# A change to a kernel

A Trainium2 kernel in Tile. Each change is traced through the code before it is run; then its result is given, and at the end why.

## The inputs

From the reference program:

~~~python
D_MODEL = 1024
BATCH = 1
SEQ = 512
DEPTH = 1
CHUNK = 64
GMLP_GROUPS = 8
GMLP_GROUP_DIM = 64
GMLP_WIDTH = GMLP_GROUPS * GMLP_GROUP_DIM
GMLP_BLOCK = 128
DIFF_HEADS = 8
DIFF_QK_DIM = 64
DIFF_V_DIM = 2 * DIFF_QK_DIM
DIFF_QK_WIDTH = DIFF_HEADS * 2 * DIFF_QK_DIM
DIFF_WIDTH = DIFF_HEADS * DIFF_V_DIM
Q_BLOCK = 128
N_GROUPS = 4
EXPERTS_PER_GROUP = 8
N_EXPERTS = N_GROUPS * EXPERTS_PER_GROUP
EXPERT_TOPK = 2
EXPERT_HIDDEN = 512
DISPATCH_BLOCK = 256
ALPHA = (2.0 * DEPTH) ** 0.25
BETA = (8.0 * DEPTH) ** -0.25
LN_EPS = 1e-5
RMS_EPS = 1e-5
OFF_U = 0
OFF_V = OFF_U + GMLP_WIDTH
OFF_Q = OFF_V + GMLP_WIDTH
OFF_K = OFF_Q + DIFF_QK_WIDTH
OFF_VAL = OFF_K + DIFF_QK_WIDTH
OFF_GA = OFF_VAL + DIFF_WIDTH
OFF_GB = OFF_GA + D_MODEL
IN_WIDTH = OFF_GB + D_MODEL
kernel_name = 'hybrid_gmlp_diffattn_hmoe_deepnorm'
~~~

The reference program's inputs, by name, type and shape:

~~~text
x: float32 [1, 512, 1024]
w_in: float32 [1, 1024, 6144]
b_in: float32 [1, 6144]
sg_ln_g: float32 [1, 512]
sg_ln_b: float32 [1, 512]
sg_w: float32 [1, 8, 128, 128]
sg_b: float32 [1, 8, 128]
w_branch_a: float32 [1, 512, 1024]
lam_q1: float32 [1, 64]
lam_k1: float32 [1, 64]
lam_q2: float32 [1, 64]
lam_k2: float32 [1, 64]
subln_g: float32 [1, 128]
w_branch_b: float32 [1, 1024, 1024]
w_out: float32 [1, 1024, 1024]
ln1_g: float32 [1, 1024]
ln1_b: float32 [1, 1024]
w_group: float32 [1, 1024, 4]
b_group: float32 [1, 4]
w_expert: float32 [1, 1024, 32]
b_expert: float32 [1, 32]
w_gate: float32 [1, 32, 1024, 512]
w_up: float32 [1, 32, 1024, 512]
w_down: float32 [1, 32, 512, 1024]
ln2_g: float32 [1, 1024]
ln2_b: float32 [1, 1024]
~~~

## The kernel

This version passes the check below. Parts that the changes do not touch are left out, as marked.

~~~python
import math
from contextlib import ExitStack
import concourse.bass as bass
import concourse.tile as tile
from concourse import mybir
from concourse.bass import ds
from concourse._compat import with_exitstack
F32 = mybir.dt.float32
F32R = mybir.dt.float32r
BF = mybir.dt.bfloat16
F16 = mybir.dt.float16
I32 = mybir.dt.int32
# ... lines 13 to 17 left out
T = 512
D = 1024
NT = 4
HEADS = 8
E = 32
FF = 512
# ... lines 24 to 31 left out
OFF_Q, OFF_K, OFF_VAL, OFF_GA, OFF_GB = 1024, 2048, 3072, 4096, 5120
# ... lines 33 to 35 left out
def hybrid_block(ctx: ExitStack, tc: tile.TileContext, x, w_in, b_in, sg_ln_g, sg_ln_b, sg_w, sg_b,
                 w_branch_a, lam_q1, lam_k1, lam_q2, lam_k2, subln_g, w_branch_b, w_out,
# ... lines 38 to 41 left out
    V, S, G, P = nc.vector, nc.scalar, nc.gpsimd, nc.tensor
    psum = ctx.enter_context(tc.tile_pool(name="psum", bufs=1, space=PS))
    def bank(tag):
        return psum.tile([128, 512], F32, name="ps_" + tag, tag=tag, bufs=4)
# ... lines 46 to 48 left out
    const = ctx.enter_context(tc.tile_pool(name="const", bufs=1, side="left"))
    ident = const.tile([128, 128], F32, name="ident")
    G.memset(ident, 0.0)
    G.affine_select(out=ident, in_=ident, pattern=[[-1, 128]], compare_op=OP.not_equal, fill=1.0,
                    base=0, channel_multiplier=1)
    eps_c = const.tile([128, 1], F32, name="eps_c")
    G.memset(eps_c, EPS)
    def bcast(pool, src, off, n, name, **kw):
        t = pool.tile([128, n], F32, name=name, **kw)
        G.dma_start(t, dram(src, off, [[0, 128], [1, n]]))
        return t
    RS = const.tile([128, NT, E], F32, name="RS")
    O1 = const.tile([128, NT, E], F32, name="O1")
# ... lines 62 to 64 left out
    big = mkpool(ctx, "big", "right")
    def slot(tag, dtype=F32, shape=(128, 4, 512)):
# ... lines 67 to 73 left out
        elif tag[0] == "S":
# ... lines 75 to 78 left out
    def split(src, hi, lo):
        S.copy(hi, src)
        V.tensor_sub(lo, src, hi.bitcast(F32))
    wcount = [0]
    def wunit(parts, nsplit=3):
        return wsplit(wload(parts), nsplit)
    def wload(parts):
        raw = big.tile([128, 2, 512], F32, name="wraw", tag="raw", bufs=2)
        c = 0
        for src, row0, ld, col0, n in parts:
            nc.sync.dma_start(raw[:, :, c:c + n], dram(src, row0 * ld + col0, [[ld, 128], [128 * ld, 2], [1, n]]))
            c += n
        return raw
    def wsplit(raw, nsplit=3):
        w = slot(f"W{wcount[0] % nsplit}", F32R, [128, 2] + list(raw.shape[1:]))
        wcount[0] += 1
        split(raw, w[:, 0], w[:, 1])
        return w[:, 0], w[:, 1]
    def mm3(o, lh, ll, rh, rl, first, last):
        P.matmul(o, lhsT=lh, rhs=rh, start=first, stop=False)
        P.matmul(o, lhsT=lh, rhs=rl, start=False, stop=False)
        P.matmul(o, lhsT=ll, rhs=rh, start=False, stop=last)
    for i in range(2):
        big.tile([128, 2, 512], F32, name="wraw", tag="raw", bufs=2)
    W_ = [slot(f"W{i}", F32R) for i in range(3)]
    X = [slot(f"X{i}", F32R) for i in range(4)]
    O = [slot(f"O{i}") for i in range(4)]
    xT = [(X[d // 2][:, 2 * (d % 2)], X[d // 2][:, 2 * (d % 2) + 1]) for d in range(8)]
    oT = []
# ... lines 108 to 111 left out
    def transpose_x(d, xs):
        pt = bank("w")
        for t in range(NT):
            P.transpose(pt[:, t * 128:(t + 1) * 128], xs[:, t], ident)
        split(pt, *xT[d])
# ... lines 117 to 127 left out
    G.iota(dist, pattern=[[-1, 512]], base=384, channel_multiplier=1, allow_small_or_imprecise_dtypes=True)
    S.activation(dist, dist, AF.Abs)
# ... lines 130 to 137 left out
    bcol = const.tile([128, 49], F32, name="bcol")
    sub8 = const.tile([128, 1], F32, name="sub8")
    def bias_columns():
        pb = bank("w")
        P.transpose(pb[:, :49], brow, ident[:49, :49])
        V.tensor_copy(bcol, pb[:, :49])
        V.tensor_scalar(sub8, bcol[:, 48:49], 1.0 - LAM_INIT, None, op0=OP.mult)
# ... lines 145 to 147 left out
    for i, src in enumerate((lam_q1, lam_k1, lam_q2, lam_k2)):
        G.dma_start(lq[:, i, :], dram(src, 0, [[0, 128], [1, 64]]))
    def lambda_value():
# ... lines 151 to 154 left out
        S.activation(lexp, lsum, AF.Exp)
        V.tensor_scalar(lam, lexp[:, 0:1], lexp[:, 1:2], LAM_INIT, op0=OP.subtract, op1=OP.add)
    unit_list = []
    for u in range(4):
        for k2 in range(4):
            unit_list.append([(w_in, k2 * 256, 6144, OFF_Q + u * 256, 256), (w_in, k2 * 256, 6144, OFF_K + u * 256, 256)])
        unit_list += [u * 8 + k4 for k4 in range(2)]
    for part in (1, 0):
        unit_list += [[(w_in, k2 * 256, 6144, part * 512, 512)] for k2 in range(4)]
    uraw, usplit = {}, {}
    def unit_load(i):
        if i >= len(unit_list) or i in uraw:
            return
        parts = unit_list[i]
        if isinstance(parts, int):
            u, k4 = divmod(parts, 8)
            uraw[i] = big.tile([128, 4, 256], F32, name="wraw", tag="raw", bufs=2)
            nc.sync.dma_start(uraw[i], dram(w_in, k4 * 512 * 6144 + OFF_VAL + u * 256,
                                            [[6144, 128], [128 * 6144, 4], [1, 256]]))
        else:
            uraw[i] = wload(parts)
    steps = []
    def later(n, *fs):
        while len(steps) < n:
            steps.append([])
        steps[n - 1] += fs
    def step():
        if steps:
            for f in steps.pop(0):
                f()
    def unit_hi(i):
        w = slot(f"W{wcount[0] % 3}", F32R, [128, 2] + list(uraw[i].shape[1:]))
        wcount[0] += 1
        S.copy(w[:, 0], uraw[i])
# ... lines 189 to 196 left out
    def project_qk(u):
        acc = [bank("acc") for _ in range(4)]
        xs = {}
        for k2 in range(4):
            i = 6 * u + k2
            if u == 0:
                if k2 == 0:
# ... lines 204 to 211 left out
                if k2 < 2:
                    xs.update({d: load_x(d) for d in range(2 * k2 + 4, 2 * k2 + 6)})
                if k2 < 3:
                    unit_load(k2 + 2)
                    for d in range(2 * k2 + 2, 2 * k2 + 4):
                        transpose_x(d, xs[d])
                if k2 == 2:
                    bias_columns()
            hi, lo = unit(i)
            for c in range(4):
                for kk in range(2):
                    k = 2 * k2 + kk
                    cs = slice(c * 128, (c + 1) * 128)
                    mm3(acc[c], hi[:, kk, cs], lo[:, kk, cs], xT[k][0], xT[k][1], k == 0, k == 7)
                if k2 == 3:
                    take_qk(u, c, acc[c])
                step()
    qk = {}
    def take_qk(u, c, ps):
# ... lines 231 to 235 left out
        hi = qp.tile([128, T], F32R, name="qh" if c < 2 else "kh", bufs=2)
        lo = qp.tile([128, T], F32R, name="ql", bufs=2) if c < 2 else kl
        b = bcol[:, 8 * (1 + c // 2) + h:8 * (1 + c // 2) + h + 1]
        S.activation(hi, ps, AF.Identity, bias=b)
        V.scalar_tensor_tensor(lo, ps, b, hi.bitcast(F32), op0=OP.add, op1=OP.subtract)
        if c < 2:
            moves = ((QS[0:64, 0], hi[0:64]), (QS[64:128, 0], lo[0:64]),
                     (QS[64:128, 1], hi[64:128]), (QS[0:64, 1], lo[64:128]))
        else:
            moves = ((K1[0:64, 0], hi[0:64]), (K1[64:128, 0], hi[0:64]),
                     (K1[0:64, 1], hi[64:128]), (K1[64:128, 1], hi[64:128]))
        for dst, src in moves:
            nc.sync.dma_start(dst.bitcast(F32), src.bitcast(F32))
    def project_v(u):
# ... lines 250 to 252 left out
        raw = [bank("acc") for _ in range(2)]
        for k4 in range(2):
            hi, lo = unit(6 * u + 4 + k4)
            for t in range(NT):
                ts = slice(t * 128, (t + 1) * 128)
                o = raw[t // 2][:, (t % 2) * 256:(t % 2) * 256 + 256]
                for kk in range(4):
                    k = 4 * k4 + kk
                    st = k == 0 and t % 2 == 0
                    P.matmul(o, lhsT=xT[k][0][:, ts], rhs=hi[:, kk], start=st, stop=False, skip_group_check=True)
                    P.matmul(o, lhsT=xT[k][0][:, ts], rhs=lo[:, kk], start=False, stop=False, skip_group_check=True)
                    P.matmul(o, lhsT=xT[k][1][:, ts], rhs=hi[:, kk], start=False, stop=k == 7, skip_group_check=True)
                if k4 == 1 and t % 2:
                    t2 = t // 2
                    vf = qp.tile([128, 2, 256], F32, name="vf", bufs=1)
                    V.tensor_tensor(vf, raw[t2].rearrange("p (t c) -> p t c", t=2),
                                    bv[:, None, :].to_broadcast([128, 2, 256]), op=OP.add)
                    later(1, lambda vf=vf, d=slice(2 * t2, 2 * t2 + 2): split(vf, vh[:, d], vl[:, d]))
# ... lines 271 to 273 left out
    def head_bias(h):
        if h < HEADS:
            biases[h] = ap.tile([128, 512], F32, name="bias", tag="bias")
            G.tensor_scalar(biases[h], dist, -8.0 * 2.0 ** -(h + 1), None, op0=OP.mult)
    o32 = []
    def head_steps(base, h, QS, K1, kl, vh, vl, at_once=False):
# ... lines 280 to 282 left out
        def scores(qt):
            nk = 128 * (qt + 1)
            nm = max(nk, 256)
            qs = slice(qt * 128, (qt + 1) * 128)
            sp = [bank("w"), bank("w")]
            for c in range(2):
                P.matmul(sp[c][:, :nm], lhsT=QS[:, c, qs], rhs=K1[:, c, :nm], start=True, stop=False)
                half = slice(c * 64, c * 64 + 64)
# ... lines 291 to 296 left out
        def exps(qt):
            for c in range(2):
                j = qt * 2 + c
                S.activation(ee[qt][c], ee[qt][c], AF.Exp, bias=small["nmx"][:, j:j + 1], scale=-1.0,
                             accum_out=small["sm"][:, j:j + 1])
        def weights(qt):
            j, ra = slice(qt * 2, qt * 2 + 2), small["ra"]
            V.reciprocal(ra[:, j], small["sm"][:, j])
            V.tensor_scalar(ra[:, qt * 2 + 1:qt * 2 + 2], ra[:, qt * 2 + 1:qt * 2 + 2], lam, -1.0, op0=OP.mult, op1=OP.mult)
        def scale(qt):
            ra = small["ra"]
            S.activation(ee[qt][1], ee[qt][1], AF.Copy, scale=ra[:, qt * 2 + 1:qt * 2 + 2])
# ... lines 309 to 311 left out
        def transposed(g):
            pt = bank("w")
# ... lines 314 to 317 left out
            for i, (qt, kt) in enumerate(blocks):
                P.transpose(pt[:, i * 128:(i + 1) * 128], ee[qt][0][:, kt * 128:(kt + 1) * 128], ident)
# ... lines 320 to 323 left out
        def values():
            small["po"] = po = bank("w")
            vs = slice((h % 2) * 128, (h % 2) * 128 + 128)
            plan = ((0, 0, 0, 512), (1, 1, 0, 384), (2, 2, 256, 256), (3, 2, 0, 256))
            for kt, g, c0, n in plan:
                for i, (l, r) in enumerate(((vh, 0), (vh, 1), (vl, 0))):
                    P.matmul(po[:, 512 - n:], lhsT=l[:, kt, vs], rhs=aT[g][r][:, c0:c0 + n],
                             start=kt == 0 and i == 0, stop=kt == 3 and i == 2)
        def finish_head():
            o32.append(O[2 + h // 4][:, h % 4])
            S.copy(o32[h], small["po"])
# ... lines 335 to 347 left out
        for i, qt in enumerate((3, 2, 1, 0)):
            plan += [(i + n, f(g, qt)) for n, g in ((4, differ), (3, scale), (2, weights), (1, exps))]
        for i, g in enumerate((2, 1, 0)):
# ... lines 351 to 354 left out
    def mean_squares(o32):
        pm = bank("w")
        for r in range(2):
            sq = [ap.tile([128, T], F32, name="sq", tag=tag) for tag in ("e30", "e31", "bias", "sq")]
            for c in range(4):
                S.activation(sq[c], o32[4 * r + c], AF.Square)
# ... lines 361 to 364 left out
    def sublayer_norm(o32, pm):
# ... lines 366 to 379 left out
        S.activation(rinv[:, 0], pm, AF.Sqrt, bias=eps_c)
        V.reciprocal(rinv[:, 0], rinv[:, 0])
        S.copy(rms, rinv[:, 0])
        S.activation(rinv[:, 1], rms.bitcast(F32), AF.Copy, scale=low[:, 0:1])
        V.scalar_tensor_tensor(rms, rinv[:, 0], low[:, 1:2], rinv[:, 1], op0=OP.mult, op1=OP.add)
        on = []
        for h in range(HEADS):
            pb = bank("w")
            P.matmul(pb, lhsT=hsel[:, h], rhs=rms, start=True, stop=True)
            on.append(gp.tile([128, T], F32, name="on", bufs=2))
            V.scalar_tensor_tensor(on[h], o32[h], sub8, pb, op0=OP.mult, op1=OP.mult)
            if h % 2:
                O[h // 2] = slot(f"O{h // 2}", F32R)
                for i in range(2):
                    oT.append((O[h // 2][:, 2 * i], O[h // 2][:, 2 * i + 1]))
                    split(on[h - 1 + i], *oT[-1])
    with tc.manual_schedule():
        head_bias(0)
        for u in range(4):
            project_qk(u)
            if u == 0:
                lambda_value()
            vh, vl = project_v(u)
            if u < 3:
                for j in range(2):
                    head_steps(12 * j, 2 * u + j, *qk.pop(2 * u + j), vh, vl)
            else:
                head_steps(0, 6, *qk.pop(6), vh, vl)
    def project_uv(part, dst, manual):
        if part == 0:
            ms.append(mean_squares(o32))
        acc = [bank("acc") for _ in range(NT)]
        buv = bcast(gp1, b_in, part * 512, 512, "buv")
        for k2 in range(4):
            hi, lo = unit(24 + 4 * (1 - part) + k2)
            for t in range(NT):
                ts = slice(t * 128, (t + 1) * 128)
                for kk in range(2):
                    k = 2 * k2 + kk
                    mm3(acc[t], xT[k][0][:, ts], xT[k][1][:, ts], hi[:, kk], lo[:, kk], k == 0, k == 7)
                step()
        for t in range(NT):
            V.tensor_tensor(dst[:, t], acc[t], buv, op=OP.add)
            S.activation(dst[:, t], dst[:, t], AF.Gelu)
    ms = []
    with tc.manual_schedule():
        project_uv(1, vv, True)
        while steps:
            step()
# ... lines 429 to 435 stand in the diff
    zT = [(Z[f // 2][:, 2 * (f % 2)], Z[f // 2][:, 2 * (f % 2) + 1]) for f in range(4)]
    slot("E0")
    gm = ExitStack()
    gp = mkpool(gm, "gp", "left")
    sublayer_norm(o32, pm)
    if "oT" in dbg:
        for h in range(HEADS):
            nc.sync.dma_start(dbg["oT"][h], oT[h][0].bitcast(F32))
            nc.sync.dma_start(dbg["oTl"][h], oT[h][1].bitcast(F32))
    sgg = bcast(gp, sg_ln_g, 0, 512, "sgg")
    sgb = bcast(gp, sg_ln_b, 0, 512, "sgb")
    bsr = gp.tile([8, 128], F32, name="bsr")
    G.dma_start(bsr, sg_b[0])
    pb = bank("w")
    P.transpose(pb[:, :8], bsr, ident[:8, :8])
    bs = gp.tile([128, 8], F32, name="bs")
    V.tensor_copy(bs, pb[:, :8])
    wsr = gp.tile([128, 8, 128], F32, name="wsr")
    nc.sync.dma_start(wsr, sg_w[0].rearrange("g t s -> t g s"))
    G.memset(wsr[0:64, :, 64:128], 0.0)
    wsT = []
    for g in range(2):
        pt = bank("w")
        for i in range(4):
            P.transpose(pt[:, i * 128:(i + 1) * 128], wsr[:, 4 * g + i, :], ident)
        th = gp.tile([128, 4, 128], F32R, name=f"wsh{g}")
        tl = gp.tile([128, 4, 128], F32R, name=f"wsl{g}")
        split(pt.rearrange("p (a b) -> p a b", a=4), th, tl)
        wsT.append((th, tl))
    vvh = gp.tile([128, NT, 512], F32R, name="vvh")
    vvl = gp.tile([128, NT, 512], F32R, name="vvl")
    def norm_stats(pool, src, nchunk, name):
        st = pool.tile([128, nchunk, 6], F32, name=name + "st", bufs=2)
        for i in range(nchunk):
            V.bn_stats(st[:, i], src[:, i * 512:(i + 1) * 512])
        return norm_finish(pool, st, name)
    def norm_finish(pool, st, name):
        mv = pool.tile([128, 2], F32, name=name + "mv", bufs=2)
        V.bn_aggr(mv, st)
        rstd = pool.tile([128, 1], F32, name=name + "rstd", bufs=2)
        S.activation(rstd, mv[:, 1:2], AF.Sqrt, bias=eps_c)
        V.reciprocal(rstd, rstd)
        return mv[:, 0:1], rstd
    for t in range(NT):
        mean, rstd = norm_stats(gp, vv[:, t], 1, "sg")
# ... lines 481 to 483 left out
    for g in range(8):
        pm = bank("w")
        gs = slice(g * 64, (g + 1) * 64)
        po = pm[:, :256].rearrange("p (n c) -> p n c", n=4)
        mm3(po, wsT[g // 4][0][:, g % 4], wsT[g // 4][1][:, g % 4], vvh[:, :, gs], vvl[:, :, gs], True, True)
        V.scalar_tensor_tensor(vv[:, :, gs], po, bs[:, g:g + 1], uu[:, :, gs], op0=OP.add, op1=OP.mult)
    for f in range(4):
        pt = bank("w")
        for t in range(NT):
            P.transpose(pt[:, t * 128:(t + 1) * 128], vv[:, t, f * 128:(f + 1) * 128], ident)
        split(pt, *zT[f])
    if "zT" in dbg:
        for f in range(4):
            nc.sync.dma_start(dbg["zT"][f], zT[f][0].bitcast(F32))
            nc.sync.dma_start(dbg["zTl"][f], zT[f][1].bitcast(F32))
# ... lines 499 to 504 left out
    S_ = [slot(f"S{i}", F32R) for i in range(4)]
# ... lines 506 to 512 left out
    rp1 = mkpool(p4, "rp1", "left")
    rz = mkpool(p4, "rz", "left")
    def big4(i, name, shape=(128, 2, T)):
        return (rp1 if i else rp0).tile(list(shape), F32, name=name, tag=f"t{i}")
    big4(0, "part")
    LA = rq.tile([128, NT, 40], F32, name="LA")
    M8 = rq.tile([128, NT, 2, 8], F32, name="M8")
    wb = rq.tile([128, NT, E], F32, name="wb")
    gx = rq.tile([128, NT, 8], F32, name="gx")
    gw = rq.tile([128, 3, NT], F32, name="gw")
    G.memset(LA, -BIG)
    ring = ["E0", "E1", "E2", "O0", "O1", "O2", "O3", "Z0", "Z1", "X0", "X1", "X2", "X3", "S0", "S1"]
    chunks = {}
    NP = E // 2
    order = [(p, c) for p in range(NP - 2) for c in range(12)]
    for cs in ((0, 8), (8, 10), (10, 12)):
        order += [(p, c) for p in (NP - 2, NP - 1) for c in range(*cs)]
    where = {pc: i for i, pc in enumerate(order)}
    def chunk_load(dst, i, kk):
        p, c = order[i]
        if c < 8:
            src = dram((w_gate, w_up)[c // 4], (2 * p * D + 256 * (c % 4) + 128 * kk) * FF,
                       [[FF, 128], [D * FF, 2], [1, FF]])
        elif p < NP - 1 or c < 10:
            src = dram(w_down, (2 * p * FF + 256 * (c % 2) + 128 * kk) * D + 512 * ((c - 8) // 2),
                       [[D, 128], [FF * D, 2], [1, 512]])
        else:
            for j in range(2):
                nc.sync.dma_start(dst[:, j].rearrange("p (k c) -> p k c", k=4),
                                  dram(w_down, (2 * p + j) * FF * D + 512 + 256 * (c - 10) + 128 * kk,
                                       [[D, 128], [128 * D, 4], [1, 128]]))
            return
        nc.sync.dma_start(dst, src)
    held = {}
    def halves(tag):
        if tag not in held:
            if tag == "raw":
                held[tag] = [big.tile([128, 2, 512], F32, name="craw", tag="raw", bufs=2) for _ in range(2)]
            else:
                c = slot(tag, F32, (128, 2, 2, 512))
                held[tag] = [c[:, kk] for kk in range(2)]
        return held[tag]
    def load_chunks(i0, i1):
        for i in range(i0, min(i1, 12 * (E // 2))):
            if i not in chunks:
                chunks[i] = halves(ring[i % len(ring)])
                for kk in range(2):
                    chunk_load(chunks[i][kk], i, kk)
    def chunk(p, r, j, k):
        return chunks[where[p, r + k // 2]][k % 2][:, j]
    stream = [None]
    def load_unit(parts):
        raw = wload(parts)
        if stream[0] is not None:
            if 9 <= stream[0] < 19:
                load_chunks(stream[0] - 6, stream[0] - 5)
            stream[0] += 1
        return raw
    def fm_product(src, ld, col0, kt, rhs, tag, units=()):
        acc = [bank(tag) for _ in range(4)]
        for k2 in range(kt // 2):
            hi, lo = units[k2] if k2 < len(units) else wsplit(load_unit([(src, k2 * 256, ld, col0, 512)]))
            for c in range(4):
                cs = slice(c * 128, (c + 1) * 128)
                for kk in range(2):
                    k = 2 * k2 + kk
                    mm3(acc[c], hi[:, kk, cs], lo[:, kk, cs], rhs[k][0], rhs[k][1], k == 0, k == kt - 1)
        return acc
    desc = const.tile([128, 32], F32, name="desc")
    G.iota(desc, pattern=[[-1, 32]], base=32, channel_multiplier=0, allow_small_or_imprecise_dtypes=True)
    eid = const.tile([128, E], F32, name="eid")
    G.iota(eid, pattern=[[1, E]], base=0, channel_multiplier=0, allow_small_or_imprecise_dtypes=True)
    grp = const.tile([128, E], F32, name="grp")
    G.iota(grp.rearrange("p (g e) -> p g e", g=4), pattern=[[1, 4], [0, 8]], base=0, channel_multiplier=0,
           allow_small_or_imprecise_dtypes=True)
    io1 = const.tile([128, CAP], F32, name="io1")
    G.iota(io1, pattern=[[1, CAP]], base=1, channel_multiplier=0, allow_small_or_imprecise_dtypes=True)
    ones_b = const.tile([128, 128], BF, name="ones_b")
    G.memset(ones_b, 1.0)
    tri = const.tile([128, 128], BF, name="tri")
    G.affine_select(out=tri, in_=ones_b, pattern=[[1, 128]], compare_op=OP.is_gt, fill=0.0, base=0,
                    channel_multiplier=-1)
    sel = const.tile([128, NT, E], BF, name="sel")
    identb = const.tile([128, 128], F16, name="identb")
    V.tensor_copy(identb, ident)
    aux = const.tile([128, NT, E // 2, 8], F16, name="aux")
    for t in range(NT):
        G.memset(aux[:, t, :, 1], float(128 * t))
    G.iota(aux[:, :, :, 0], pattern=[[0, NT], [0, E // 2]], base=1, channel_multiplier=1,
           allow_small_or_imprecise_dtypes=True)
    wr = rz.tile([128, 8, 100], F32, name="wr")
    G.memset(wr, 0.0)
    nc.sync.dma_start(wr[:, :, 32:36], dram(w_group, 0, [[4, 128], [512, 8], [1, 4]]))
    nc.sync.dma_start(wr[:, :, 0:32], dram(w_expert, 0, [[32, 128], [128 * 32, 8], [1, 32]]))
    tmp = big4(2, "tmp")[:, 0]
    gbr, ones_f, br = tmp[0:16, 0:128], tmp[:, 128:256], tmp[:, 256:292]
    G.dma_start(gbr[0:8], dram(ln1_g, 0, [[128, 8], [1, 128]]))
    G.dma_start(gbr[8:16], dram(ln1_b, 0, [[128, 8], [1, 128]]))
    G.dma_start(br[:, 32:36], dram(b_group, 0, [[0, 128], [1, 4]]))
    G.dma_start(br[:, 0:32], dram(b_expert, 0, [[0, 128], [1, 32]]))
    rs_, rc_ = rq.tile([128, 36], F32, name="rs"), rq.tile([128, 36], F32, name="rc")
    gbc = const.tile([128, 3, 8], F32, name="gbc")
    def fold_router():
        pgb = bank("acc")
        P.transpose(pgb[:, :16], gbr, ident[:16, :16])
        V.tensor_copy(gbc[:, 0], pgb[:, 0:8])
        V.tensor_scalar(gbc[:, 1], gbc[:, 0], 1.0 / HSCALE, None, op0=OP.mult)
        V.tensor_copy(gbc[:, 2], pgb[:, 8:16])
        V.tensor_tensor(wr[:, :, 64:100], wr[:, :, 0:36], gbc[:, 2, :, None].to_broadcast([128, 8, 36]), op=OP.mult)
        V.tensor_tensor(wr[:, :, 0:36], wr[:, :, 0:36], gbc[:, 0, :, None].to_broadcast([128, 8, 36]), op=OP.mult)
        G.memset(ones_f, 1.0)
        psc = bank("acc")
        for d in range(8):
            P.matmul(psc[:, :100], lhsT=ones_f, rhs=wr[:, d], start=d == 0, stop=d == 7)
        V.tensor_copy(rs_, psc[:, 0:36])
        V.tensor_add(rc_, psc[:, 64:100], br)
    for n in range(2):
        if n == 1:
            stream[0] = 0
            load_chunks(0, 3)
            for t in range(NT):
                nc.sync.dma_start(h[t], x[0, t * 128:(t + 1) * 128, :])
        part = [big4(c, f"part{c}") for c in range(2)]
        pc = [part[c // 2][:, c % 2] for c in range(4)]
        gate = fm_product(w_in, 6144, OFF_GB + n * 512, 8, xT, "acc", () if n else gate_units)
        for c in range(4):
            S.activation(pc[c], gate[c], AF.Sigmoid, bias=bcol[:, 40 + 4 * n + c:41 + 4 * n + c])
# ... lines 640 to 647 stand in the diff
        for c in range(4):
            sg = sgt[:, c % 2]
            S.activation(sg, gate[c], AF.Sigmoid, bias=bcol[:, 32 + 4 * n + c:33 + 4 * n + c])
# ... lines 651 to 656 stand in the diff
    lg = [lgb0[:, 0], mv.tile([128, 512], F32, name="lg1", tag="ohT")]
    lb = [lgb0[:, 1], mv.tile([128, 512], F32, name="lb1", tag="tok1")]
    for n in range(2):
        for v, src in ((lg[n], ln1_g), (lb[n], ln1_b)):
            G.dma_start(v, dram(src, n * 512, [[0, 128], [1, 512]]))
            G.tensor_scalar(v, v, ALPHA, None, op0=OP.mult)
    hT0, hTs = {}, {}
    raws, units = {}, {}
    def w_out_load(v):
        if v < 8:
            raws[v] = load_unit([(w_out, (v % 4) * 256, 1024, (v // 4) * 512, 512)])
    def w_out_split(v):
        if v < 8:
            if v >= 5:
                ring.append(f"W{wcount[0] % 3}")
            if v == 7:
                ring.insert(-2, "raw")
            units[v] = wsplit(raws.pop(v))
    def out_proj(acc, v, t):
        hi, lo = units[v]
        ts = slice(t * 128, (t + 1) * 128)
        for kk in range(2):
            k = 2 * (v % 4) + kk
            mm3(acc[t], sT[k][0][:, ts], sT[k][1][:, ts], hi[:, kk], lo[:, kk], k == 0, k == 7)
    def residual(acc, n, t):
        hn = h[t][:, n * 512:(n + 1) * 512]
        V.scalar_tensor_tensor(hn, hn, ALPHA, acc[t], op0=OP.mult, op1=OP.add)
    def stats(n, t):
        V.bn_stats(st1[t][:, n], h[t][:, n * 512:(n + 1) * 512])
    def transposes(n, t):
        pt = bank("acc")
        for i in range(4):
            P.transpose(pt[:, i * 128:(i + 1) * 128], h[t][:, n * 512 + i * 128:n * 512 + (i + 1) * 128], ident)
        if t % 2 == 0:
            hTs[n, t // 2] = big4(2 if n else 1 - t // 2, "hT", (128, 2, 4, 128))
        hT = hTs[n, t // 2][:, t % 2]
        S.copy(hT, pt.rearrange("p (a b) -> p a b", a=4))
        return hT
    def norm_scalars(pool, st, name):
        mv = pool.tile([128, 2], F32, name=name + "mv", bufs=2)
        V.bn_aggr(mv, st)
        rstd = pool.tile([128, 1], F32, name=name + "rstd", bufs=2)
        S.activation(rstd, mv[:, 1:2], AF.Sqrt, bias=eps_c)
        V.reciprocal(rstd, rstd)
        nb = pool.tile([128, 1], F32, name=name + "nb", bufs=2)
        V.tensor_scalar(nb, mv[:, 0:1], rstd, -1.0, op0=OP.mult, op1=OP.mult)
        return rstd, nb
    def logits_mm(t, hT1):
        pl = bank("acc")
        for d in range(8):
            src = hT0[t] if d < 4 else hT1
            P.matmul(pl[:, :36], lhsT=src[:, d % 4], rhs=wr[:, d, 0:36], start=d == 0, stop=d == 7)
        return pl
    def choose(t, pl, rstd, u):
        L, m8, o1 = LA[:, t], M8[:, t], O1[:, t]
        V.scalar_tensor_tensor(L[:, :36], pl[:, :36], rstd, u, op0=OP.mult, op1=OP.add)
        if "L" in dbg:
            nc.sync.dma_start(dbg["L"][t], L[:, :36])
        i8 = rq.tile([128, 2, 8], U32, name="i8", bufs=2)
        M = rq.tile([128, E], F32, name="M", bufs=2)
        V.max(out=m8[:, 0], in_=L[:, 32:40])
        V.max_index(out=i8[:, 0], in_max=m8[:, 0], in_values=L[:, 32:40])
        V.tensor_scalar(M, grp, i8[:, 0, 0:1], -BIG, op0=OP.not_equal, op1=OP.mult)
        V.tensor_add(M, M, L[:, 0:32])
        V.max(out=m8[:, 1], in_=M)
        V.max_index(out=i8[:, 1], in_max=m8[:, 1], in_values=M)
        V.tensor_scalar(o1, eid, i8[:, 1, 0:1], None, op0=OP.is_equal)
        V.scalar_tensor_tensor(sel[:, t], eid, i8[:, 1, 1:2], o1, op0=OP.is_equal, op1=OP.add)
    def rank_mm(t):
        pr = bank("acc")
# ... lines 727 to 734 left out
    def evacuate(pg, first=False):
        shape = (128, 8, 128)
        xe = big4(0, "xe", shape) if first else mv.tile(list(shape), F32, name="xe", tag="xh")
        for d in range(8):
            src = pg[d // 4][:, (d % 4) * 128:(d % 4 + 1) * 128]
            g, b = gbc[:, 0 if first else 1, d:d + 1], gbc[:, 2, d:d + 1]
            if d < 4:
                S.activation(xe[:, d], src, AF.Identity, bias=b, scale=g)
            else:
                V.tensor_scalar(xe[:, d], src, g, b, op0=OP.mult, op1=OP.add)
        return xe
    def gather0_mm(pg, t):
        for d in range(8):
            P.matmul(pg[d // 4][:, (d % 4) * 128:(d % 4 + 1) * 128], lhsT=h[t][:, d * 128:(d + 1) * 128],
                     rhs=oh0[:, t], start=d % 4 == 0 and t == 0, stop=t == NT - 1,
                     skip_group_check=True)
    def gate_exps():
        V.tensor_tensor(gx[:, :, 0:4], LA[:, :, 32:36], M8[:, :, 0, 0:1].to_broadcast([128, NT, 4]), op=OP.subtract)
        V.tensor_sub(gx[:, :, 4:5], M8[:, :, 1, 1:2], M8[:, :, 1, 0:1])
        S.activation(gx[:, :, 0:5], gx[:, :, 0:5], AF.Exp)
        S.activation(warm, eps_c, AF.Silu)
    def gate_weights():
        gs, w1, w2 = [gw[:, i] for i in range(3)]
        V.tensor_reduce(gs, gx[:, :, 0:4], axis=AX, op=OP.add)
        ex = gx[:, :, 4]
        V.scalar_tensor_tensor(w1, ex, 1.0, gs, op0=OP.add, op1=OP.mult)
        V.reciprocal(w1, w1)
        V.tensor_mul(w2, w1, ex)
        V.tensor_sub(wb, sel, O1)
        V.tensor_mul(wb, wb, w2[:, :, None].to_broadcast([128, NT, E]))
        V.tensor_mul(O1, O1, w1[:, :, None].to_broadcast([128, NT, E]))
        V.tensor_add(Wm, O1, wb)
        flat = lambda v: v.rearrange("p t e -> p (t e)")
        ax = aux.rearrange("p t q j -> p (t q) j")[:, :, 2:8].rearrange("p q (e j) -> p q e j", j=3)
        wv, rv = [flat(v).rearrange("p (q e) -> p q e", e=2) for v in (Wm, wb)]
        V.tensor_scalar(ax[:, :, :, 0], wv, WSCALE, None, op0=OP.mult)
        V.scalar_tensor_tensor(rv, wv, WSCALE, ax[:, :, :, 0], op0=OP.mult, op1=OP.subtract)
        V.tensor_copy(ax[:, :, :, 1], rv)
        V.tensor_sub(ax[:, :, :, 2], rv, ax[:, :, :, 1])
    def norm1(t):
        rstd, nb = norm_scalars(rq, st1[t], "l1")
        u = rq.tile([128, 36], F32, name="u", bufs=2)
        V.scalar_tensor_tensor(u, rs_, nb, rc_, op0=OP.mult, op1=OP.add)
        S.activation(h[t], h[t], AF.Identity, bias=nb, scale=rstd)
        return rstd, u
    for v in range(2):
        w_out_load(v)
    w_out_split(0)
    w_out_load(2)
    w_out_split(1)
    w_out_load(3)
    with tc.manual_schedule():
        S.activation(warm, eps_c, AF.Sqrt)
        acc0 = [bank("acc") for _ in range(NT)]
        for v in range(4):
            w_out_split(v + 2)
            w_out_load(v + 4)
            for t in range(NT):
                out_proj(acc0, v, t)
        acc1 = [bank("w") for _ in range(NT)]
        w_out_split(6)
        for t in range(NT):
            out_proj(acc1, 4, t)
            residual(acc0, 0, t)
            stats(0, t)
        w_out_split(7)
        for t in range(NT):
            out_proj(acc1, 5, t)
            hT0[t] = transposes(0, t)
        load_chunks(13, 17)
        ready, hT1, pl = {}, {}, {}
        def half1(t):
            hT1[t] = transposes(1, t)
            ready[t] = norm1(t)
        def rank_of(t):
            rank(t, rank_mm(t))
        for t in range(NT):
            out_proj(acc1, 6, t)
            if t >= 1:
                half1(t - 1)
            out_proj(acc1, 7, t)
            if t >= 1:
                pl[t - 1] = logits_mm(t - 1, hT1[t - 1])
            residual(acc1, 1, t)
            stats(1, t)
            if t >= 1:
                if t == 2:
                    oh0 = rq.tile([128, NT, CAP * 2], F32, name="oh0")
                if t >= 2:
                    rank_of(t - 2)
                choose(t - 1, pl[t - 1], *ready[t - 1])
        load_chunks(17, 19)
        t = NT - 1
        pg = [bank("w"), bank("w")]
        half1(t)
        gather0_mm(pg, 0)
        pl[t] = logits_mm(t, hT1[t])
        rank_of(t - 1)
        choose(t, pl[t], *ready[t])
        gather0_mm(pg, 1)
        gather0_mm(pg, 2)
        rank_of(t)
        gather0_mm(pg, 3)
        xe = evacuate(pg, True)
        gate_exps()
    def gate_up(p, xe, filler=None):
        pg, pu = bank("acc"), bank("acc")
        for o, base in ((pg, 0), (pu, 4)):
            for k in range(8):
                if filler and base and k % 2:
# ... lines 845 to 849 left out
        if p:
            done = where[p, 7] + 1
            load_chunks(done - 8 + AHEAD, done + AHEAD)
        return pg, pu
    with tc.manual_schedule():
        gu = gate_up(0, xe)
        gate_weights()
    ring += ["E4", "E3"]
    AHEAD = len(ring)
# ... lines 859 to 863 left out
    HS = [sTp.tile([128, 4, D], F16, name=f"hs{i}", tag=f"S{2 + i}") for i in range(2)]
# ... lines 865 to 870 left out
    def split_h(t):
        hs[t] = [HS[t // 2][:, 2 * (t % 2) + j] for j in range(2)]
        S.activation(hs[t][0], h[t], AF.Copy, scale=HSCALE)
        V.scalar_tensor_tensor(hs[t][1], h[t], HSCALE, hs[t][0], op0=OP.mult, op1=OP.subtract)
    def scale_h(eng, t, n):
        cs = slice(n * 512, (n + 1) * 512)
        eng.tensor_mul(y[t][:, cs], h[t][:, cs], lg[n])
        eng.tensor_add(y[t][:, cs], y[t][:, cs], lb[n])
# ... lines 879 to 890 left out
    def slot_info(p, ohf, tag="w"):
        pi = bank(tag)
# ... lines 893 to 902 left out
        V.tensor_scalar(ohT, tok1, tid, None, op0=OP.is_equal)
        return ohT
    def glu(pg, pu, scale=1.0 / WSCALE):
        sl = mw.tile([128, FF], F32, name="sl", tag="olo")
        S.activation(sl, pg, AF.Silu)
        V.scalar_tensor_tensor(sl, sl, scale, pu, op0=OP.mult, op1=OP.mult)
        return sl
    def glu_transpose(sl, tag="w", hT=None):
        pt = bank(tag)
        for f in range(4):
            P.transpose(pt[:, f * 128:(f + 1) * 128], sl[:, f * 128:(f + 1) * 128], ident)
        if hT is None:
            hT = mv.tile([128, 4, 128], F32, name="hT", tag="xh")
        S.copy(hT, pt.rearrange("p (a b) -> p a b", a=4))
        return hT
    def down_mm(p, n, hT, ks=range(4), po=None):
        if po is None:
            po = bank("acc")
# ... lines 921 to 926 left out
    def down(p, n, hT, ws):
# ... lines 928 to 930 left out
        S.activation(oh, po, AF.Copy, scale=ws)
        V.scalar_tensor_tensor(ol, po, ws, oh.bitcast(F32), op0=OP.mult, op1=OP.subtract)
        return oh, ol
    def combine(p, n, ohT, oh, ol):
        pcs = [bank("w") for _ in range(NT)]
        for i, o in enumerate((oh, ol)):
# ... lines 937 to 941 left out
    def overflow():
        mx = nc.values_load(cnti[0:1, E:E + 1], min_val=0, max_val=T)
        with tc.If(mx > CAP):
# ... lines 945 to 948 left out
            with tc.For_i(0, E, 1) as e:
                V.tensor_scalar(ecur, ecur, -1.0, None, op0=OP.add)
                ce = nc.values_load(cnti[0:1, ds(e, 1)], min_val=0, max_val=T)
                with tc.If(ce > CAP):
                    for t in range(NT):
# ... lines 954 to 956 left out
                        pgu = [bank("acc"), bank("acc")]
                        for d2 in range(2):
                            hx = mw.tile([128, 4, 128], F32, name="hx", tag="ohi")
                            pt = bank("w")
# ... lines 961 to 969 left out
                            for i in range(4):
                                k = 4 * d2 + i
                                for src, o in ((w_gate, pgu[0]), (w_up, pgu[1])):
                                    for c in range(2):
                                        cs = slice(c * 256, (c + 1) * 256)
                                        w = mw.tile([128, 1, 256], F32, name="ow")
                                        G.dma_start(w, src[0][ds(e, 1), k * 128:(k + 1) * 128, cs]
                                                    .rearrange("o p f -> p o f"))
                                        P.matmul(o[:, cs], lhsT=hx[:, i], rhs=w[:, 0],
                                                 start=k == 0 and c == 0, stop=k == 7, skip_group_check=True)
                        aT = glu_transpose(glu(*pgu, 1.0), hT=mv.tile([128, 4, 128], F32, name="aT", tag="ohT"))
                        for n in range(2):
                            po = bank("acc")
                            for k in range(4):
                                for c in range(2):
                                    cs = slice(n * 512 + c * 256, n * 512 + (c + 1) * 256)
                                    w = mw.tile([128, 1, 256], F32, name="ow")
                                    G.dma_start(w, w_down[0][ds(e, 1), k * 128:(k + 1) * 128, cs]
# ... lines 988 to 994 left out
    def counts():
        pn = bank("w")
# ... lines 997 to 1001 left out
    def ln2_params():
        l2 = halves(ring[12 * (E // 2) % len(ring)])
        for i, src in enumerate((ln2_g, ln2_b)):
            nc.sync.dma_start(l2[i], dram(src, 0, [[0, 128], [512, 2], [1, 512]]))
        return l2
    def y_banks():
        pc = [bank("w") for _ in range(NT)]
        return pc, lambda t: P.matmul(pc[t], lhsT=ident, rhs=y[t][:, 512:], start=True, stop=False,
                                      skip_group_check=True)
    def pair(p, gu, ohf, nxt):
        tid, ws = slot_info(p, ohf)
        sl = glu(*gu)
        pg = [bank("acc"), bank("acc")]
# ... lines 1015 to 1022 left out
        load_chunks(12 * p + 8 + AHEAD, 12 * (p + 1) + AHEAD)
# ... lines 1024 to 1032 left out
    def last_pairs(gu, ohf, nxt):
        pp = (NP - 2, NP - 1)
        l2 = ln2_params()
        spare = [ring[(12 * NP + i) % len(ring)] for i in range(1, 5)]
        for tag in spare:
            held.pop(tag, None)
# ... lines 1039 to 1054 left out
        def split_out(p, n, po, cs):
            oh, ol = [v[:, cs] for v in ov[p, n]]
            S.activation(oh, po[:, cs], AF.Copy, scale=ws[p])
            V.scalar_tensor_tensor(ol, po[:, cs], ws[p], oh.bitcast(F32), op0=OP.mult, op1=OP.subtract)
        pg = [bank("acc"), bank("acc")]
        expand(pp[0], gu, ohf, "w", lambda: gather_mm(pg, nxt, 0, 8))
        xe = evacuate(pg)
        pc, preload = y_banks()
        gu = gate_up(pp[1], xe, preload)
        S.activation(warm2, eps_c, AF.Silu)
        expand(pp[1], gu, nxt, "acc")
        S.activation(warm2, eps_c, AF.Sqrt)
        full = slice(0, 512)
        p0 = {}
        def combine0(ps, ts, ending):
            for t in ts:
                if t not in p0:
                    p0[t] = bank("acc")
            for p in ps:
# ... lines 1074 to 1080 left out
        def combine1(p, cs, stop=False):
            for h in range(2):
                for t in range(NT):
                    P.matmul(pc[t][:, cs], lhsT=ohT[p][:, t * 128:(t + 1) * 128], rhs=ov[p, 1][h][:, cs],
                             start=False, stop=stop and h == 1, skip_group_check=True)
        def columns(po, m):
            p = pp[1]
            cs = slice(m * 128, (m + 1) * 128)
            for k in range(4):
                for j in range(2):
                    P.matmul(po[j * 64:(j + 1) * 64, cs], lhsT=hT[p][:, k, j * 64:(j + 1) * 64],
# ... lines 1092 to 1104 left out
        most, rest = slice(0, 256), slice(256, 512)
        po = [bank("acc"), bank("acc")]
# ... lines 1107 to 1115 left out
        finish(l2, pc)
    def finish(l2, pc):
        mv2 = mw.tile([128, NT, 2], F32, name="mv2")
        sc = mw.tile([128, NT, 2], F32, name="sc")
        z = slot(ring[(12 * NP + 5) % len(ring)])
        diag = slot(ring[(12 * NP + 6) % len(ring)], F32, (128, 16, 128))
        pz = [bank("acc") for _ in range(NT)]
        def shift(t):
            P.matmul(pz[t], lhsT=ident, rhs=l2[1][:, 1], start=True, stop=False, skip_group_check=True)
        def aggregate(t):
            V.bn_aggr(mv2[:, t], st2[t])
            S.activation(sc[:, t, 0:1], mv2[:, t, 1:2], AF.Sqrt, bias=eps_c)
        def scaled(t):
            V.scalar_tensor_tensor(z[:, t], pc[t], mv2[:, t, 0:1], l2[0][:, 1], op0=OP.subtract, op1=OP.mult)
        def offset(t):
            V.tensor_scalar(sc[:, t, 1:2], mv2[:, t, 0:1], sc[:, t, 0:1], -1.0, op0=OP.mult, op1=OP.mult)
        def normal(t):
            yn = y[t][:, 0:512]
            S.activation(yn, yn, AF.Identity, bias=sc[:, t, 1:2], scale=sc[:, t, 0:1])
        def affine(eng, t, cs=slice(0, 512)):
            yn = y[t][:, cs]
            eng.tensor_mul(yn, yn, l2[0][:, 0, cs])
            eng.tensor_add(yn, yn, l2[1][:, 0, cs])
        def first(t):
            yn = y[t][:, 0:512]
            nc.sync.dma_start(out[0, t * 128:(t + 1) * 128, 0:512], yn)
        def second(t):
            P.matmul(pz[t], lhsT=diag[:, t], rhs=z[:, t], start=False, stop=True, skip_group_check=True)
            S.copy(y[t][:, 512:], pz[t])
            nc.sync.dma_start(out[0, t * 128:(t + 1) * 128, 512:], y[t][:, 512:])
        shift(0)
        for t in range(NT):
            V.bn_stats(st2[t][:, 1], pc[t])
# ... lines 1149 to 1157 left out
            S.activation(diag[:, t], ident, AF.Copy, scale=sc[:, t, 0:1])
            if t == 0:
                normal(0)
                affine(G, 0)
                first(0)
# ... lines 1163 to 1166 left out
            if t == 2:
                affine(G, 1)
                first(1)
        a, b = slice(0, 256), slice(256, 512)
# ... lines 1171 to 1176 left out
        first(3)
        first(2)
    with tc.manual_schedule():
        load_chunks(0, AHEAD + 8)
# ... lines 1181 to 1189 left out
        G.iota(tok1, pattern=[[1, T]], base=1, channel_multiplier=0, allow_small_or_imprecise_dtypes=True)
# ... lines 1191 to 1196 left out
    with tc.manual_schedule():
# ... lines 1198 to 1201 left out
_INS = ['x', 'w_in', 'b_in', 'sg_ln_g', 'sg_ln_b', 'sg_w', 'sg_b', 'w_branch_a', 'lam_q1', 'lam_k1', 'lam_q2',
        'lam_k2', 'subln_g', 'w_branch_b', 'w_out', 'ln1_g', 'ln1_b', 'w_group', 'b_group', 'w_expert', 'b_expert',
        'w_gate', 'w_up', 'w_down', 'ln2_g', 'ln2_b']
_OUTS = [((1, 512, 1024), 'float32')]
def kernel(**inputs):
# ... lines 1207 to 1211 left out
    for name in _INS:
        a = _np.ascontiguousarray(inputs[name])
        arrays[f"in_{name}_dram"] = a
        args.append(nc.dram_tensor(f"in_{name}_dram", a.shape, mybir.dt.from_np(a.dtype), kind="ExternalInput").ap())
    for i, (shape, dtype) in enumerate(_OUTS):
        dt = mybir.dt.from_np(_np.dtype(dtype))
        args.append(nc.dram_tensor(f"out_{i}_dram", shape, dt, kind="ExternalOutput").ap())
# ... lines 1219 to 1221 left out
    got = tuple(r.results[0][f"out_{i}_dram"] for i in range(len(_OUTS)))
    return got[0]
~~~

## The check

Each version is built for the chip and then run in the instruction-level simulator with its race detector on. The run must end, and the outputs must be finite and agree with the reference within bounds. A version can fail by a data race, a semaphore race, a deadlock, NaN or inf, wrong values, a read of memory that it has not written, or a refusal by the build. The simulator fills memory that was never written with NaN and refuses most reads of bytes that still belong to an earlier tile. Tile gives a tile its slot at its first write; tiles of one tag take their slots in the order in which the code first writes them, while other ready work may be reordered; a deadlock over slots is found when the kernel is built. The race detector takes semaphore waits and drains, with what follows from them, as order. Queue order serves between TensorE's matmuls and transposes, except in the row-tile case below; on another engine it does not order a compute instruction's write after an earlier compute instruction's read, whatever the distance. It also counts as data races, when nothing orders them, two engines on one PSUM bank and 32-partition quadrant, reads included; two matmuls from different row tiles of one tiling mode into one bank and quadrant; and two Pool instructions in which different Q7 cores both read or both write the same 16 partitions, the cores being counted from each operand's start partition. A wait on an engine's compute instruction covers its earlier compute instructions. Most reads of SBUF or PSUM bytes last written under another tensor's name are refused, padding included.

## Change 1, to the kernel above

~~~diff
--- before.py
+++ after.py
@@ -429,7 +429,7 @@
     head_steps(0, 7, *qk.pop(7), vh, vl, True)
     project_uv(0, uu, False)
     pm = ms[0]
-    gate_units = [wunit([(w_in, k2 * 256, 6144, OFF_GB, 512)]) for k2 in range(2)]
+    gate_units = [wunit([(w_in, k2 * 256, 6144, OFF_GB, 512)]) for k2 in range(3)]
     att.close()
     late = mkpool(ctx, "late", "right")
     Z = [slot(f"Z{i}", F32R) for i in range(2)]
@@ -640,8 +640,6 @@
         prod = fm_product(w_branch_b, 1024, n * 512, 8, oT, "w")
         for c in range(4):
             V.tensor_mul(pc[c], pc[c], prod[c])
-        if n == 0:
-            fold_router()
         prod = fm_product(w_branch_a, 1024, n * 512, 4, zT, "acc")
         gate = fm_product(w_in, 6144, OFF_GA + n * 512, 8, xT, "w")
         sgt = big4(2, "sg")
@@ -651,6 +649,8 @@
             V.tensor_mul(sg, sg, prod[c])
             V.tensor_add(pc[c], pc[c], sg)
             split(pc[c], *sT[4 * n + c])
+        if n == 0:
+            fold_router()
     st1 = [rq.tile([128, 2, 6], F32, name=f"st1{t}") for t in range(NT)]
     warm = const.tile([128, 1], F32, name="warm")
     lgb0 = mv.tile([128, 2, 512], F32, name="lgb0", tag="xh")
~~~

### Trace

1. The diff, hunk by hunk.
   - Hunk 1: `gate_units` grows from `range(2)` to `range(3)`. It touches tags W0 to W2, `raw` (bufs=2) and `wcount`.
   - Hunk 2: `fold_router()` for n == 0 leaves its place after the `w_branch_b` product. It touched two "acc" banks (`pgb`, `psc`), the tile `tmp` (tag t2), `wr`, `gbc`, `rs_` and `rc_`.
   - Hunk 3: the same call now ends the n == 0 body, after the last `split(pc[c], ...)`.

2. Does the third held unit overrun the three W tags? Each `wsplit` takes `W{wcount % 3}`. The three gate units take three different tags; call them Wa, Wb, Wc. In `fm_product` for the first gate, k2 = 0, 1, 2 read `units[k2]`. At k2 = 3, `wsplit(load_unit(...))` returns to Wa, whose readers are the k2 = 0 matmuls already issued in code. The new split waits for those and nothing earlier waits for it.

3. Does the count shift later? Formerly the gate used 2 preloaded units and 2 in the loop; now it uses 3 and 1. The total is 4 both ways, so `wcount` afterwards, and with it `ring.append(f"W{wcount[0] % 3}")`, is unchanged. For n = 0 `stream[0]` is None, so `load_unit` behaves as `wload` and no chunk load moves. Each `raw` tile is read by its own split before the third load needs the slot. Hunk 1 closes.

4. Hunks 2 and 3: who reads what `fold_router` writes? In the printed lines `wr`, `rs_`, `rc_` and `gbc` are read in `logits_mm`, `norm1` and `evacuate`, all after the loop over n. The values are therefore still made in time by code order.

5. What does `fold_router` itself read? `tmp = big4(2, "tmp")[:, 0]`, with `gbr`, `ones_f` and `br` as views. `P.transpose(pgb[:, :16], gbr, ...)` reads `gbr`, `G.memset(ones_f, 1.0)` writes a view, the eight `psc` matmuls read it, and `V.tensor_add(rc_, psc[:, 64:100], br)` reads `br`. So `tmp` lives until the end of `fold_router`.

6. Who else uses tag t2? `big4(2, ...)` gives tag t2 from `rp1`, so `sgt = big4(2, "sg")` shares t2 with `tmp`, and `hT` in `transposes(1, t)` takes it later. `tmp` is first written by its DMAs before the loop. The first write of `sgt` is `S.activation(sg, gate[c], AF.Sigmoid, ...)` at c = 0, and with one slot it needs the release of `tmp`, hence the completion of every access to `tmp` in `fold_router`, the closing `V.tensor_add` included. The default count of `mkpool` is in left-out lines; `big` passes `bufs=2` explicitly for `raw`, which suggests one.

7. Can `fold_router` simply run ahead of that activation? The region is outside `manual_schedule`, so ready work may be reordered. Its first instruction writes `pgb = bank("acc")`, and "acc" has `bufs=4`. The "acc" sequence for n = 0 is now: gate GB, 4 banks; prod of `w_branch_a`, 4 banks; then `pgb`, `psc`. Formerly `pgb` and `psc` stood between the two groups of four. First writes of one tag keep code order, so `pgb` comes after all four banks of `prod` are taken.

8. When does a bank of `prod` come free? Its only reader is `V.tensor_mul(sg, sg, prod[c])`. For c = 0 that needs `sg` written, hence `sgt` placed. The chain closes:
   - `sgt` waits for the release of `tmp`;
   - that release waits for the transpose of `gbr` and the later reads;
   - the transpose waits for an "acc" bank;
   - every "acc" bank is held by `prod[0..3]`, and the first waits for `sg`.

   All four banks are occupied, since `fm_product` allocates four and `w_branch_a` writes c = 0..3.

9. Could the "w" banks or n = 1 break the circle? `gate` for OFF_GA sits in "w" and has no claim on "acc". Iteration n = 1 comes later in both tags and frees nothing. In the former order `pgb` took a bank freed by the GB gate's sigmoids, and `tmp` ended before `sgt` began.

10. Weighing. Hunk 1 is harmless by steps 2 and 3. Hunks 2 and 3 form a circle between tag t2 and the four "acc" banks that no reordering opens, given a single t2 slot. It should be met while the kernel is built, before any value or race could be examined. The forecast is a deadlock over slots; the remaining doubt is the unprinted buffer count of `rp1`.

Verdict before the run: it deadlocks (chance of passing: 4 in 100).

### Result

The version deadlocked.

~~~text
DeadlockException: Deadlock detected!
Tile sX0_3709 (needed by I-3710, InstDMACopy from kernel.py::545) is waiting for a slot of tag 'X0' of pool 'big' (bufs=1); all of that tag's slots are held by sX0_82.
Tile sX1_3717 (needed by I-3718, InstDMACopy from kernel.py::545) is waiting for a slot of tag 'X1' of pool 'big' (bufs=1); all of that tag's slots are held by sX1_83.
Tile sX2_3725 (needed by I-3726, InstDMACopy from kernel.py::545) is waiting for a slot of tag 'X2' of pool 'big' (bufs=1); all of that tag's slots are held by sX2_84.
Tile sO0_3503 (needed by I-3504, InstDMACopy from kernel.py::545) is waiting for a slot of tag 'O0' of pool 'big' (bufs=1); all of that tag's slots are held by sO0_2483.
Tile sO1_3539 (needed by I-3540, InstDMACopy from kernel.py::545) is waiting for a slot of tag 'O1' of pool 'big' (bufs=1); all of that tag's slots are held by sO1_2496.
Tile sO2_3571 (needed by I-3572, InstDMACopy from kernel.py::545) is waiting for a slot of tag 'O2' of pool 'big' (bufs=1); all of that tag's slots are held by sO2_2509.
Tile sO3_3603 (needed by I-3604, InstDMACopy from kernel.py::545) is waiting for a slot of tag 'O3' of pool 'big' (bufs=1); all of that tag's slots are held by sO3_2522.
Tile sZ0_3635 (needed by I-3636, InstDMACopy from kernel.py::545) is waiting for a slot of tag 'Z0' of pool 'late' (bufs=1); all of that tag's slots are held by sZ0_2446.
Tile sZ1_3704 (needed by I-3705, InstDMACopy from kernel.py::545) is waiting for a slot of tag 'Z1' of pool 'late' (bufs=1); all of that tag's slots are held by sZ1_2447.
Tile sg_3165 (needed by I-3166, InstActivation from kernel.py::648) is waiting for a slot of tag 't2' of pool 'rp1' (bufs=1); all of that tag's slots are held by tmp_2740.
Tile ps_acc_3186 (needed by I-3187, InstMatmult from kernel.py::617) is waiting for a slot of tag 'acc' of pool 'psum' (bufs=4); all of that tag's slots are held by ps_acc_2983, ps_acc_2984, ps_acc_2985, ps_acc_2986.
[cut]
~~~

## Trying a fix

Step 8 found this circle. `sg_3165` (line 648) waits for t2, held by `tmp_2740`; `ps_acc_3186`, the `pgb` transpose at line 617, waits for "acc", held by `prod`, `ps_acc_2983` to `ps_acc_2986`. The line 545 entries show waiting chunk loads; the message is cut.

~~~diff
--- before.py
+++ after.py
@@ -614,5 +614,5 @@
     gbc = const.tile([128, 3, 8], F32, name="gbc")
     def fold_router():
-        pgb = bank("acc")
+        pgb = bank("w")
         P.transpose(pgb[:, :16], gbr, ident[:16, :16])
         V.tensor_copy(gbc[:, 0], pgb[:, 0:8])
@@ -622,5 +622,5 @@
         V.tensor_tensor(wr[:, :, 0:36], wr[:, :, 0:36], gbc[:, 0, :, None].to_broadcast([128, 8, 36]), op=OP.mult)
         G.memset(ones_f, 1.0)
-        psc = bank("acc")
+        psc = bank("w")
         for d in range(8):
             P.matmul(psc[:, :100], lhsT=ones_f, rhs=wr[:, d], start=d == 0, stop=d == 7)
@@ -642,4 +642,6 @@
             V.tensor_mul(pc[c], pc[c], prod[c])
         prod = fm_product(w_branch_a, 1024, n * 512, 4, zT, "acc")
+        if n == 0:
+            fold_router()
         gate = fm_product(w_in, 6144, OFF_GA + n * 512, 8, xT, "w")
         sgt = big4(2, "sg")
@@ -650,6 +652,4 @@
             V.tensor_add(pc[c], pc[c], sg)
             split(pc[c], *sT[4 * n + c])
-        if n == 0:
-            fold_router()
     st1 = [rq.tile([128, 2, 6], F32, name=f"st1{t}") for t in range(NT)]
     warm = const.tile([128, 1], F32, name="warm")
~~~

`pgb` and `psc` now follow the `w_branch_b` banks, which the multiplications into `pc` free without `sg`. `tmp` ends before `sgt`, and the GA gate then gets its four "w" banks. The fold stays later than before the change, behind the `w_branch_a` product, and the third gate unit stays. No tile is added, so space is unchanged. The remaining risk is a fault of the third held unit that the deadlock hid; its W and `raw` counts look sound. Chance of passing: 90 in 100.

The patched version passed the check.

The run confirms that the patched kernel builds and passes the whole check; it was not run on a chip. The patch cures the circle and adds no order for its own sake. It gives up the fold's place at the end of the n = 0 body, though the fold still follows the `w_branch_a` product. The OFF_GA gate's four "w" banks are now first written after `pgb` and `psc`, and the gate cannot hold all four until both of those are released. No run tested hunk 1 alone.

## Why change 1 failed

The rule that decides is stated with the check: tiles of one tag are first written in the order in which the code writes them, so a later tile cannot pass an earlier one that waits. Before the change the call stood ahead of `prod = fm_product(w_branch_a, ...)`. `pgb` then took a bank that the GB sigmoids release, and the last reader of `tmp` came before `sgt`.

On a chip. The build stops while the instructions are being ordered, so no program exists and nothing reaches a chip.

The trace in hindsight. Steps 6 to 8 decided it and hold. Step 6 rested on the left-out default of `mkpool`, inferred as one slot; the message's `rp1` (bufs=1) settles that, and with it the doubt left in step 10. Steps 2 and 3, which clear the third gate unit, agree with the run of the patched version, which keeps `range(3)` and passes, though not as a test of that hunk alone.

To carry over. When a call is moved past the first write of another tile, list for each tag whose slots are all held who holds them and what each holder's last access needs; check that these waits do not close a circle. A slot that is freed only by the moved call is a fault where the call itself waits, through its own slots or its inputs, for the tile that needs that slot; where the call waits for nothing of the kind and reordering is allowed, it can run ahead.
